# A change to a kernel

A Trainium2 kernel in Tile. Each change is traced through the code before it is run; then its result is given, and at the end why.

## The inputs

From the reference program:

~~~python
D_MODEL = 1024
BATCH = 1
SEQ = 512
DEPTH = 2
N_META = 16
MIX_WIDTH = D_MODEL
FOX_WIDTH = MIX_WIDTH // 2
RET_WIDTH = MIX_WIDTH - FOX_WIDTH
FOX_HEAD_DIM = 64
FOX_HEADS = FOX_WIDTH // FOX_HEAD_DIM
RET_HEADS = 4
RET_HEAD_DIM = RET_WIDTH // RET_HEADS
D_FF = -(-8 * D_MODEL // (3 * 256)) * 256
BLOCK_Q = 128
RET_CHUNK = 128
ROPE_BASE = 10000.0
EPS = 1e-6
FGATE_BIAS_MEAN = 3.0
RET_LOG_GAMMA = tuple(math.log(1.0 - 2.0 ** (-5 - h)) for h in range(RET_HEADS))
IN_SIZES = (FOX_WIDTH, FOX_WIDTH, FOX_WIDTH, FOX_HEADS, RET_WIDTH, RET_WIDTH, RET_WIDTH, RET_WIDTH)
IN_COLS = sum(IN_SIZES)
SPLIT_POINTS = tuple(int(v) for v in np.cumsum(IN_SIZES)[:-1])
kernel_name = "hymba_fox_retnet_hybrid"
_drawn_inputs = setup_inputs
def setup_inputs(seed: int = 0) -> dict:
    key = jax.random.key(seed)
    ks = jax.random.split(key, 12)
    f32 = jnp.float32
    x = jax.random.normal(ks[0], (BATCH, SEQ, D_MODEL), f32)
    meta_tokens = jax.random.normal(ks[1], (N_META, D_MODEL), f32)
    attn_norm = 1.0 + 0.02 * jax.random.normal(ks[2], (DEPTH, D_MODEL), f32)
    w_in = jax.random.normal(ks[3], (DEPTH, D_MODEL, IN_COLS), f32) * D_MODEL ** -0.5
    b_fgate = FGATE_BIAS_MEAN + 0.5 * jax.random.normal(ks[4], (DEPTH, FOX_HEADS), f32)
    ret_gn = 1.0 + 0.02 * jax.random.normal(ks[5], (DEPTH, RET_WIDTH), f32)
    w_out = jax.random.normal(ks[6], (DEPTH, MIX_WIDTH, D_MODEL), f32) * MIX_WIDTH ** -0.5
    ffn_norm = 1.0 + 0.02 * jax.random.normal(ks[7], (DEPTH, D_MODEL), f32)
    w_gate = jax.random.normal(ks[8], (DEPTH, D_MODEL, D_FF), f32) * D_MODEL ** -0.5
    w_up = jax.random.normal(ks[9], (DEPTH, D_MODEL, D_FF), f32) * D_MODEL ** -0.5
    w_down = jax.random.normal(ks[10], (DEPTH, D_FF, D_MODEL), f32) * D_FF ** -0.5
    final_norm = 1.0 + 0.02 * jax.random.normal(ks[11], (D_MODEL,), f32)
    return {"x": x, "meta_tokens": meta_tokens, "attn_norm": attn_norm, "w_in": w_in,
            "b_fgate": b_fgate, "ret_gn": ret_gn, "w_out": w_out, "ffn_norm": ffn_norm,
            "w_gate": w_gate, "w_up": w_up, "w_down": w_down, "final_norm": final_norm}
def setup_inputs(seed=0):
    import zlib
    import numpy as np
    out = dict(_drawn_inputs(seed))
    spreads = {}
    factors = {'ret_gn': 4.224, 'ffn_norm': 2.727, 'final_norm': 2.824}
    for name, (base, spread) in spreads.items():
        noise = np.random.default_rng([zlib.crc32(name.encode()), seed]).standard_normal(out[name].shape)
        drawn = base * np.exp(spread * noise) if base else spread * noise
        out[name] = __import__('jax').numpy.asarray(drawn.astype(out[name].dtype))
    for name, factor in factors.items():
        out[name] = (out[name] * factor).astype(out[name].dtype)
    return out
~~~

## The kernel

This version passes the check below. Parts that the changes do not touch are left out, as marked.

~~~python
import math
from contextlib import ExitStack
import numpy as np
import concourse.bass as bass
import concourse.tile as tile
from concourse import mybir
from concourse._compat import with_exitstack
F32 = mybir.dt.float32
F32R = mybir.dt.float32r
AF = mybir.ActivationFunctionType
ALU = mybir.AluOpType
D = 1024
NK = D // 128
SEQ = 512
META = 16
T = SEQ + META
DEPTH = 2
FH = 8
FP = FH // 2
RH = 4
DFF = 2816
NF = DFF // 128
ROUNDS = ((0, 2), (2, 6), (6, 10), (10, 14), (14, 18), (18, 22))
PLAIN = 2
SEVENTHS = (1, 2, 3, 4)
SEVEN = (0, 1, 2, 3)
HB = NK // 2
EPS = 1e-6
NBLK = SEQ // 128
TP = 128 * (NBLK + 1)
GAMMA = tuple(1.0 - 2.0 ** (-5 - h) for h in range(RH))
NEG = -1.0e30
HALF = T // 2
PSTEP = 416
UP = 1
LEAD = 14
@with_exitstack
def hybrid_kernel(ctx, tc, x_t, w_in, w_fl, w_out, w_gate, w_up, w_down, vecs, b_fg, rope, decay, mask, ident, out_t):
    nc = tc.nc
    const = ctx.enter_context(tc.tile_pool(name="const", bufs=1))
    state = ctx.enter_context(tc.tile_pool(name="state", bufs=1))
    wp = ctx.enter_context(tc.tile_pool(name="wp", bufs=2))
    tmp = ctx.enter_context(tc.tile_pool(name="tmp", bufs=2))
    h = [state.tile([128, T], F32, name=f"h{k}") for k in range(NK)]
    idt = const.tile([128, 128], F32, name="idt")
    msk = const.tile([128, T], F32, name="msk")
    pick = const.tile([32 + FH, FH], F32, name="pick")
    vec = const.tile([128, vecs.shape[1]], F32, name="vec")
    nc.scalar.dma_start(vec, vecs)
    bfg = const.tile([FH, DEPTH], F32, name="bfg")
    ones = const.tile([128, 128], F32R, name="ones")
    nc.vector.memset(ones.bitcast(F32), 1.0)
    wide = tmp.tile([128, T], F32R, name="wide", tag="sg", bufs=1)[:, 0:512]
    nc.vector.memset(wide.bitcast(F32), 1.0)
    epsc = const.tile([128, 1], F32, name="epsc")
    nc.vector.memset(epsc, EPS)
# ... lines 57 to 63 stand in the diff
        if side in phase:
            old, cm = phase.pop(side)
            cm.__exit__(None, None, None)
            phase.pop(old)
        if name:
            cm = tc.tile_pool(name=name, bufs=1, side=side, reuse_waits="tile")
            phase[side] = name, cm
            phase[name] = cm.__enter__()
    def enter_att(l):
        enter("att")
        enter("fox", "right")
        q_tiles[:] = [phase["fox"].tile([128, T], F32R, name=f"qo{s}") for s in range(2)]
        k_tiles[:] = [phase["fox"].tile([128, T], F32R, name=f"kc{s}") for s in range(2)]
        f_tiles[:] = [phase["fox"].tile([32 + FH, T], F32R, name="fs")]
        for s in range(2):
            rest = slice(64 * (1 - s), 64 * (2 - s))
            zero(l, k_tiles[s][rest].bitcast(F32))
            nc.gpsimd.memset(q_tiles[s][rest].bitcast(F32), 1.0)
        zero(l, f_tiles[0].bitcast(F32))
        p_tiles[:] = [phase["fox"].tile([128, PSTEP * NBLK + 128], F32, name="pr")]
        zero(l, ends(p_tiles[0])[96:128, :, META:2 * META])
        v_tiles[:] = [phase["fox"].tile([128, TP], F32, name=f"pd{i}") for i in range(2)]
        for t in v_tiles:
            zero(l, t[:, T:TP])
        t_tiles[:] = [phase["fox"].tile([128, NBLK + 1, T], F32R, name=f"pt{i}") for i in "hl"]
        for t in t_tiles:
            nc.gpsimd.memset(corners(t).bitcast(F32), 0.0)
        if l == 0:
            nc.gpsimd.memset(t_tiles[0][:, 4, 0:META].bitcast(F32), 0.0)
# ... lines 93 to 98 stand in the diff
    def ends(t):
        return t.rearrange("p (n c) -> p n c", c=2 * META)[:, 4::(PSTEP + 128) // (2 * META)]
    def corners(t):
        return t.rearrange("p j c -> p (j c)").rearrange("p (n c) -> p n c", c=META)[:, ::(T + 128) // META]
    def repeat(vt, c0, n, at):
        nc.scalar.copy(vt[:, at:at + 32 * n].rearrange("p (n c) -> p n c", c=32)[:, :, 0:META],
                       vt[:, c0:c0 + META].unsqueeze(1).broadcast_to([128, n, META]))
    def zero(l, t):
        nc.gpsimd.memset(t, 0.0)
    def take(lst, key):
        t = lst[rot[key] % len(lst)]
        rot[key] += 1
        return t
    def sv(t, real, p0=0, p1=128):
        if real:
            return t[p0:p1, META:T]
        return t[p0:p1, 0:T].rearrange("p (a b) -> p a b", a=2)
    def pv(ps, real, p0=0, p1=128):
        if real:
            return ps[p0:p1, 0, 0:SEQ]
        return ps[p0:p1, :, 0:HALF]
    def pieces(real):
        if real:
            return [(META, T)]
        return [(0, HALF), (HALF, T)]
    def vcol(c):
        return vec[:, c:c + 1]
    def split(hi, lo, src, pinned=False):
        return [pin(f, pinned).ins for f in (nc.scalar.copy(hi, src), nc.vector.tensor_sub(lo, src, hi.bitcast(F32)))]
    jobs = []
    later = set()
    def fetch(j):
        job = jobs[j]
        if "load" in job:
            job["load"]()
        elif "raw" not in job:
            n = job["src"].shape[1]
            job["raw"] = wp.tile([128, NK, 128], F32, name="raw", tag="raw", bufs=4)
            if j > 1:
                nc.sync.dma_start(job["raw"], job["src"]) if n == NK else \
                    nc.sync.dma_start(job["raw"][:, 0:n], job["src"])
    def slot(i):
        pool, n, size = (phase["ring"], f"f{i - 2}", HB) if i > 1 else (wp, f"{i}", NK)
        return [pool.tile([128, size, 128], F32R, name=p + n, tag=p + n, bufs=1) for p in ("whi", "wlo")]
    def wring():
        rot[""] += 1
        return slot((rot[""] - 1) % 2)
    def convert(j, upto=NK, pinned=False):
        if j >= len(jobs):
            return
        job = jobs[j]
        fetch(j)
        if "make" in job:
            if "w" not in job:
                n = job["n"]
                hi, lo = job["home"]() if "home" in job else slot(job["slot"])
                job["w"] = [(NK, hi, lo)]
                job["make"](hi[:, 0:n], lo[:, 0:n])
            return
        n = job["src"].shape[1]
        if "w" not in job:
            job["w"] = job["own"]() if job["own"] else \
                [(NK, *wring())]
            job["split"] = 0
        sub = nc.gpsimd.tensor_sub if job["pool"] else nc.vector.tensor_sub
        while job["split"] < min(n, upto):
            c0 = job["split"]
            c1 = min(n, c0 + (2 if j < 2 and c0 < 4 else 4))
            size, hi, lo = job["w"][c0 // job["w"][0][0]]
            o = c0 % size
            hi, lo = hi[:, o:o + c1 - c0], lo[:, o:o + c1 - c0]
            marks, after, before = job["after"] or (None, None, None)
            with tc.high_priority() if j == 5 else tc.issue_after(marks[after]) if after else ExitStack():
                pin(nc.scalar.copy(hi, job["raw"][:, c0:c1]), pinned)
            step = 1 if job["pool"] else c1 - c0
            with tc.issue_after(marks[before]) if before else ExitStack():
                for c in range(0, c1 - c0, step):
                    pin(sub(lo[:, c:c + step], job["raw"][:, c0 + c:c0 + c + step], hi[:, c:c + step].bitcast(F32)), pinned)
            job["split"] = c1
    def dense_steps(src, parts, pool=False, banks=False, ahead=(1, 4), own=None, wait=None, far=False, after=None):
        j = len(jobs)
        jobs.append({"src": src, "pool": pool, "own": own, "after": after})
        def chunk(k0, k, n, xs, cols, ps, done):
            def go():
                convert(j)
                if k == 0:
                    t = [psum_a() for _ in cols] if banks else psum()
# ... lines 186 to 197 left out
                for half, at_step in enumerate(ahead):
                    if k0 + k == at_step:
                        convert(j + 1, 4 * half + 4)
                        if far:
                            convert(j + 2, 4 * half + 4)
# ... lines 203 to 226 left out
    def banks(ffn):
        for cm in reversed(phase.pop("banks", [])):
# ... lines 229 to 231 left out
        phase["banks"] = cms = [tc.tile_pool(name=n, bufs=k, space=bass.MemoryType.PSUM, reuse_waits="tile") for n, k in (("psd", 2), ("psa", 4))]
        for n, cm in zip(("psd", "psa"), cms):
            phase[n] = cm.__enter__()
        rot.update(psd=0, psa=0, ffn=ffn)
    def bank_tile(key, n, i, shape):
        tag, bufs = key, n
# ... lines 238 to 242 left out
        return phase[key].tile([128, *shape], F32, name=tag, tag=tag, bufs=bufs)
    def psum(i=None):
        return bank_tile("psd", 2, i, (2, 512))
    def psum_a(i=None):
        return bank_tile("psa", 4, i, (512,))
    tags = {"tq": ("w", 4), "xsw": ("w", 4), "sq": ("w", 4), "sd": ("w", 4), "ol": ("w", 4), "z": ("w", 4),
            "z2": ("w", 4), "sqh": ("sqh", 1), "sql": ("sql", 1), "ge": ("nwt", 1), "r": ("w", 4),
            "sg": ("sg", 1), "R": ("R", 1), "nwt": ("nwt", 1), "ss": ("nwt", 1)}
    def tt(name, dt=F32):
        tag, bufs = tags[name]
        return tmp.tile([128, T], dt, name=name, tag=tag, bufs=bufs)
    def at(tag, dt=F32R, shape=(128, T), bufs=None):
        return phase["att"].tile(list(shape), dt, name=tag, tag=tag, bufs=bufs)
    def fft(tag, dt=F32R, shape=(128, T), bufs=None):
        return phase["ffn"].tile(list(shape), dt, name=tag, tag=tag, bufs=bufs)
    def col_parts(src, cols, pinned=False):
        c_all = slice(cols[0][0], cols[-1][1])
        sh = tt("sqh", F32R)
        sl = tt("sql", F32R)
        split(sh[:, c_all], sl[:, c_all], src[:, c_all], pinned)
        return sh, sl
    def first_rounding(st):
        c = slice(0, T)
        sh, sl = st["parts"] = tt("sqh", F32R), tt("sql", F32R)
        st["rounding"] = pin(nc.scalar.copy(sh[:, c], st["acc"][:, c])).ins
        pin(nc.vector.tensor_sub(sl[:, c], st["acc"][:, c], sh[:, c].bitcast(F32)))
    def col_rstd(parts, n, cols, rname, pinned=False, aside=False, mark=None):
        c_all = slice(cols[0][0], cols[-1][1])
        views = [psum_a()[:, 0:c1 - c0] for c0, c1 in cols]
# ... lines 272 to 274 left out
        with tc.high_priority():
            r = tt(rname)
            a = tt("nwt")
            for v, (c0, c1) in zip(views, cols):
                pin(nc.scalar.activation(r[:, c0:c1], v, AF.Ln, bias=epsc, scale=1.0 / n), pinned)
            if aside:
                t = tt("sq")
                for v, (c0, c1) in zip(views, cols):
                    nc.scalar.copy(t[:, c0:c1], v)
# ... lines 284 to 294 left out
    REAL = ((META, T),)
# ... lines 296 to 299 left out
    def scale_split(st, gcol, cols, then=None):
# ... lines 301 to 314 left out
    def squares(st, cols, pinned=False, att=True):
        c = slice(cols[0][0], cols[-1][1])
        acc = tt("ss")
        for k in range(NK):
# ... lines 319 to 322 left out
            else:
                sq = tt("sq")
# ... lines 325 to 327 left out
                with ExitStack() if att else tc.high_priority():
# ... lines 329 to 332 left out
        with ExitStack() if att else tc.high_priority():
            st["parts"] = col_parts(acc, cols)
    def rstd(st, cols, rname="R", pinned=False):
        st["R"] = col_rstd(st["parts"], D, cols, rname, pinned)
    def mix_tile(i):
        return at(f"mxh{i}"), at(f"mxl{i}")
# ... lines 339 to 343 left out
    def gate_weights(l, st, pinned=False):
        st["wf"] = [at(f"mx{p}2", shape=(128, HB, 128)) for p in "hl"]
# ... lines 346 to 348 left out
    def forget_gates(l, st):
# ... lines 350 to 352 left out
        else:
            for t, src in ((bfg, b_fg), (idt, ident), (msk[:, T - 128:T], mask)):
                nc.sync.dma_start(t, src)
            nc.vector.tensor_add(pick, idt[0:32 + FH, 0:FH], idt[0:32 + FH, 32:32 + FH])
        wf = st["wf"]
        psf = [psum_a() for _ in FULL]
# ... lines 359 to 363 left out
        z = tt("z")[0:FH]
        z2 = tt("z2")[0:FH]
        for ps, (c0, c1) in zip(psf, FULL):
            with ExitStack() if l else tc.high_priority():
                with ExitStack() if l else tc.issue_after(st["rounding"]):
                    nc.scalar.copy(z2[:, c0:c1], ps[32:32 + FH, 0:c1 - c0])
                nc.vector.tensor_add(z[:, c0:c1], ps[0:FH, 0:c1 - c0], z2[:, c0:c1])
        st["z"] = z
    def forget_sums(l, st):
        z = st["z"]
        z2 = tt("z2")[0:FH]
        with ExitStack() if l else tc.high_priority():
# ... lines 376 to 381 left out
            nc.scalar.copy(f_tiles[0][0:FH], z2)
            nc.vector.tensor_sub(f_tiles[0][32:32 + FH], z2, f_tiles[0][0:FH].bitcast(F32))
# ... lines 384 to 389 left out
    def transpose_into(src, offs):
        out = []
        for j0 in range(0, len(offs), 4):
            grp = offs[j0:j0 + 4]
            ps = psum_a()
            for j, o in enumerate(grp):
                nc.tensor.transpose(ps[:, 128 * j:128 * j + 128], src[:, o:o + 128], idt)
            out.append((j0, len(grp), ps[:, 0:128 * len(grp)].rearrange("p (j q) -> p j q", j=len(grp))))
        return out
    def fox_dense(l, g, ly, real, st):
        QC = REAL if real else FULL
        first = l + g == 0
        def q_done(ps):
            tq = ps if first else tt("tq")
            with tc.high_priority() if first else ExitStack():
                nc.vector.scalar_tensor_tensor(sv(tq, real), sv(ps, real) if first else pv(ps, real), RSC / 8.0, sv(ly["R"], real), ALU.mult, ALU.mult)
            st["q"] = []
            for s in range(2):
                t = at(f"qs{s}")
                a0, a1 = ROWS[s]
                b0, b1 = ROWS[1 - s]
                for o in (q_tiles[s], t):
                    nc.scalar.copy(sv(o, real, a0, a1), sv(tq, real, a0, a1))
                nc.vector.tensor_sub(sv(t, real, b0, b1), sv(tq, real, a0, a1), sv(q_tiles[s], real, a0, a1).bitcast(F32))
                st["q"].append((q_tiles[s], t))
        def k_done(ps):
            tk = ps if first else tt("tq")
            nc.vector.scalar_tensor_tensor(sv(tk, False), sv(ps, False) if first else pv(ps, False), RSC, sv(ly["R"], False), ALU.mult, ALU.mult)
            st["k"] = []
            for s in range(2):
                kc = k_tiles[s]
                kx = at(f"kx{s}")
                a0, a1 = ROWS[s]
                b0, b1 = ROWS[1 - s]
                nc.scalar.copy(kc[a0:a1, :], tk[a0:a1, :])
                nc.scalar.copy(kx[b0:b1, :], tk[a0:a1, :])
                nc.vector.tensor_sub(kx[a0:a1, :], tk[a0:a1, :], kc[a0:a1, :].bitcast(F32))
                hd = 2 * g + s
                own, of = kc[b0:b0 + 32 + FH, :], f_tiles[0].bitcast(F32)
                if g:
                    nc.gpsimd.tensor_scalar(own, of, pick[:, hd:hd + 1], 0.0, ALU.mult, ALU.add)
                elif s:
                    nc.scalar.activation(own, of, AF.Copy, scale=pick[:, hd:hd + 1])
                else:
                    with tc.high_priority():
                        nc.vector.tensor_scalar(own, of, pick[:, hd:hd + 1], 0.0, ALU.mult, ALU.add)
                st["k"].append((kc, kx))
        def v_done(ps):
            vt = v_tiles[0]
            for t, (c0, c1) in zip(ps, FULL):
                nc.vector.scalar_tensor_tensor(vt[:, c0:c1], t[:, 0:c1 - c0], RSC, ly["R"][:, c0:c1],
                                               ALU.mult, ALU.mult)
            repeat(vt, SEQ, 1, SEQ + 32)
            if not real:
                repeat(vt, 0, 2, SEQ + 64)
            st["vt"] = vt
        def own():
            return [(HB, *[at(f"mx{p}{i}", shape=(128, HB, 128)) for p in "hl"]) for i in range(2)]
        return [dense_steps(w_in[l, 3 * g + i], [(0, lambda k: ly["x"][k], NK, c, f)], g > 0 or (i == 2 and not first), i == 2,
                            ((), (6, 6))[i] if first and i < 2 else (1, 4), own if first and i == 2 else None, ly["wait"] if first and i < 2 else None)
                for i, (c, f) in enumerate(((QC, q_done), (FULL, k_done), (FULL, v_done)))]
    def fox_steps(g, st, ly, real):
        blocks = list(range(0 if real else -1, NBLK))
        todo = [(s, b) for s in range(2) for b in blocks]
        info = {}
        def values():
            st["v"] = [at(f"vv{s}", shape=(128, 5, 128)) for s in range(2)]
            for j0, n, p3 in transpose_into(st["vt"], KOFF):
                for s in range(2):
                    v = st["v"][s][:, j0:j0 + n]
                    a0, a1 = ROWS[s]
                    b0, b1 = ROWS[1 - s]
                    nc.scalar.copy(v[:, :, a0:a1], p3[:, :, a0:a1])
                    nc.vector.tensor_sub(v[:, :, b0:b1], p3[:, :, a0:a1], v[:, :, a0:a1].bitcast(F32))
            st["mt"] = at("mixt", F32)
        def span(b):
            nq = META if b < 0 else 128
            nk = META if b < 0 else META + 128 * (b + 1)
            return nq, nk, (0 if b < 0 else META + 128 * b)
        def scores(s, b):
            nq, nk, q0 = span(b)
            m0 = T - max(nk, 128)
            segs = FULL if nk == T else ((0, nk),)
            pt = take(pm_tiles, "pm") if b < 0 else p_tiles[0][:, PSTEP * b:PSTEP * b + nk]
            mins = []
            normalise()
            for c0, c1 in segs:
                sc = psum_a()
                for i, (qq, kk) in enumerate(zip(st["q"][s], st["k"][s])):
                    nc.tensor.matmul(sc[0:nq, 0:c1 - c0], qq[:, q0:q0 + nq], kk[:, c0:c1],
                                     start=(i == 0), stop=(i == 1))
                nm = tmp.tile([128, 1], F32, name="nmax", tag="nmax", bufs=6)
                with tc.high_priority():
                    nc.vector.tensor_tensor_reduce(pt[0:nq, c0:c1], sc[0:nq, 0:c1 - c0], msk[0:nq, m0 + c0:m0 + c1],
                                                   -1.0, 3.0e38, ALU.add, ALU.min, nm[0:nq])
                mins.append(nm)
            nmax = mins[0]
            if len(mins) > 1:
                nc.vector.tensor_tensor(nmax, mins[0], mins[1], ALU.min)
# ... lines 489 to 497 stand in the diff
            if b == blocks[-1]:
                st["ends"] = at("pe", F32, (32, NBLK, 32), 2)
                nc.vector.transpose(st["ends"], ends(p_tiles[0])[96:128])
# ... lines 501 to 510 stand in the diff
                nc.vector.reciprocal(rs, rs)
                nc.vector.tensor_scalar_mul(pr, pr, rs)
        def turn(s, b):
            nq, nk, q0 = span(b)
            pth, ptl = t_tiles
            if (s, b) == todo[-2]:
                normalise()
            if b < 0:
                e = at("pm", F32, (128, 32))[64:96]
                nc.vector.transpose(e, info[s, b])
                nc.scalar.copy(pth[64:64 + META, 4, 0:META], e[0:META, 0:META])
                nc.vector.tensor_sub(pth[96:96 + META, 4, 0:META], e[0:META, 0:META], pth[64:64 + META, 4, 0:META].bitcast(F32))
                return
            for j0, n, p3 in transpose_into(info[s, b], [128 * j for j in range(b + 1)]):
                split(pth[:, j0:j0 + n, q0:q0 + nq], ptl[:, j0:j0 + n, q0:q0 + nq], p3[:, :, 0:nq])
            if b == blocks[-1]:
                e = st["ends"][0:META, :, 32 - META:32]
                nc.scalar.copy(corners(pth)[0:META, 1:], e)
                nc.vector.tensor_sub(corners(ptl)[0:META, 1:4], e[:, 0:3], corners(pth)[0:META, 1:4].bitcast(F32))
                nc.vector.tensor_sub(pth[32:32 + META, 4, SEQ:T], e[:, 3], pth[0:META, 4, SEQ:T].bitcast(F32))
        def product(s):
            mt, v, pt = st["mt"], st["v"][s], t_tiles
            a0, a1 = ROWS[s]
            b0, b1 = ROWS[1 - s]
            ol = tt("ol")
            if not real:
                po = psum_a()
                nc.tensor.matmul(po[:, 0:META], v[:, 4, :], pt[0][:, 4, 0:META], start=True, stop=True)
                with tc.high_priority():
                    nc.scalar.copy(ol[a0:a1, 0:META], po[b0:b1, 0:META])
                    nc.vector.tensor_add(mt[a0:a1, 0:META], po[a0:a1, 0:META], ol[a0:a1, 0:META])
            po = psum_a()
            for j in range(5):
                c0 = max(0, KOFF[j] - META)
                for i, pp in enumerate(pt if j < 4 else pt[:1]):
                    nc.tensor.matmul(po[:, c0:SEQ], v[:, j, :], pp[:, j, META + c0:T],
                                     start=(j == 0 and i == 0), stop=(j == 4))
            with tc.high_priority():
# ... lines 549 to 558 stand in the diff
        steps = []
        n = len(todo)
        lag = 3
        for i in range(n + lag):
            if i < n:
                steps.append(lambda a=todo[i]: scores(*a))
            if i == 1:
                steps.append(values)
            if i >= lag:
                s, b = todo[i - lag]
                if s == 1 and b == blocks[0]:
                    steps.append(late(lambda: product(0)))
                steps.append(lambda a=(s, b): turn(*a))
        steps.append(lambda: product(1))
        cut = len(steps) - lag - 1
        return steps[:cut], steps[cut:]
    KOFF = (0, 128, 256, 384, SEQ)
    KLEN = (128, 128, 128, 128, META)
    def ret_dense(l, hd, ly, real, st, which, other):
        QC = REAL if real else FULL
        def rope_done(nm, rl):
            def go(ps):
                xsw = tt("xsw")
                nc.scalar.copy(sv(xsw, rl, 0, 64), pv(ps, rl, 64, 128))
                nc.scalar.copy(sv(xsw, rl, 64, 128), pv(ps, rl, 0, 64))
                nc.vector.tensor_mul(sv(xsw, rl), sv(xsw, rl), sv(ly["sr"], rl))
                t1 = tt("tq")
                nc.vector.tensor_mul(sv(t1, rl), pv(ps, rl), sv(ly["cr"], rl))
                nc.vector.tensor_add(sv(t1, rl), sv(t1, rl), sv(xsw, rl))
                th = at(nm + "h")
                tl = at(nm + "l")
                split(sv(th, rl), sv(tl, rl), sv(t1, rl))
                st[nm] = (th, tl)
            return go
        def v_done(ps):
            vr = v_tiles[1]
            nc.vector.scalar_tensor_tensor(sv(vr, False), pv(ps, False), RSC, sv(ly["R"], False), ALU.mult, ALU.mult)
            repeat(vr, SEQ, 2, SEQ + 32)
            st["vr"] = vr
        def g_done(ps):
            sg = tt("sg")
            nc.vector.scalar_tensor_tensor(sv(sg, real), pv(ps, real), RSC, sv(ly["R"], real), ALU.mult, ALU.mult)
            st["sg"] = sg
            if hd > 1:
                with tc.issue_after(other["rounded"]) if hd == 2 else ExitStack():
                    silu(sv(sg, real), LOGS)
                return
            u, v = sv(tt("ge"), real), sv(at("gr", F32), real)
            x = sv(sg, real)
            nc.vector.tensor_scalar_max(u, x, -80.0)
            nc.scalar.activation(u, u, AF.Exp, scale=-1.0)
            nc.scalar.activation(v, u, AF.Ln, bias=onec)
            nc.scalar.activation(v, v, AF.Exp, scale=-1.0)
            st["open"] = u, v, x
        base = 3 * FP + 4 * hd
        job = {"q": (0, QC, rope_done("rq", real)), "k": (1, FULL, rope_done("rk", False)),
               "v": (2, FULL, v_done), "g": (3, QC, g_done)}
        return sum([dense_steps(w_in[l, base + job[c][0]], [(0, lambda k: ly["x"][k], NK, job[c][1], job[c][2])], True)
                    for c in which], [])
    def ret_steps(l, hd, st, real):
        QC = REAL if real else FULL
        qlo = META if real else 0
        kept = {}
        def values():
            vh = at("rvh", shape=(128, 5, 128))
            vl = at("rvl", shape=(128, 5, 128))
            mean = tmp.tile([128, 5, 1], F32, name="mean", tag="mean")
            for j0, n, p3 in transpose_into(st["vr"], KOFF):
                c = tt("sq")[:, 0:128 * n].rearrange("p (j d) -> p j d", j=n)
                mn = mean[:, j0:j0 + n]
                with tc.high_priority():
                    nc.vector.tensor_reduce(mn, p3, axis=mybir.AxisListType.X, op=ALU.add)
                    nc.vector.scalar_tensor_tensor(c, mn.broadcast_to([128, n, 128]), -1.0 / 128.0, p3, ALU.mult, ALU.add)
                if j0 < 4:
                    split(vh[:, j0:j0 + n], vl[:, j0:j0 + n], c)
                else:
                    nc.scalar.copy(vh[0:64, 4], c[0:64, 0])
                    nc.scalar.copy(vl[64:128, 4], c[64:128, 0])
                    nc.vector.tensor_sub(vh[64:128, 4], c[64:128, 0], vl[64:128, 4].bitcast(F32))
            st["rv"] = (vh, vl)
        def q_start(j):
            return max(qlo, KOFF[j] if j < 4 else SEQ)
        def scores(grp):
            if grp[0] == 0:
                dec = at("dec", F32, (128, T), 1)
# ... lines 644 to 647 left out
            sd = tt("sd")
# ... lines 649 to 651 left out
            for j in grp:
# ... lines 653 to 656 left out
                for c0, c1 in (((0, HALF), (HALF, n)) if n > 512 else ((0, n),)):
                    if ps is None or n > 512:
                        ps = psum_a()
# ... lines 660 to 669 left out
            sh = at("rsh", bufs=3)
            sl = at("rsl", bufs=3)
            full = used if kn == 128 else used - n
            with tc.high_priority() if hd == RH - 1 and grp[0] == 2 else ExitStack():
                st["rounded"] = nc.scalar.copy(sh[:, 0:full], sd[:, 0:full]).ins
                nc.vector.tensor_sub(sl[:, 0:full], sd[:, 0:full], sh[:, 0:full].bitcast(F32))
            if full < used:
                e = end_tiles[hd % 2]
                d4 = sd[0:kn, full:used]
                nc.scalar.copy(e[0:kn], d4)
                nc.vector.tensor_sub(e[32:32 + kn], d4, e[0:kn].bitcast(F32))
                nc.scalar.copy(e[64:64 + kn], d4)
                kept["e"] = e
            kept["t", grp[0]] = (sh, sl)
        def product(grp):
            vh, vl = st["rv"]
            if grp[0] == 0:
                st["po"] = psum_a()
                st["d"] = at("d", F32, bufs=2)
            po, d = st["po"], st["d"]
            for j in grp:
                used, g0 = kept[j]
                q0 = q_start(j)
                qa = max(q0, META)
                sh, sl = kept["t", g0]
                if j == 4:
                    nc.tensor.matmul(po[:, SEQ - META:SEQ], vh[:, 4, :], kept["e"], start=False, stop=True)
                else:
                    for i, (a, b) in enumerate(((vh, sh), (vh, sl), (vl, sh))):
                        nc.tensor.matmul(po[:, qa - META:SEQ], a[:, j, :], b[:, used + qa - q0:used + T - q0],
                                         start=(j == 0 and i == 0), stop=False)
                if j == 0 and not real:
                    pm = psum_a()
                    for i, (a, b) in enumerate(((vh, sh), (vh, sl), (vl, sh))):
                        nc.tensor.matmul(pm[:, 0:META], a[:, 0, :], b[:, 0:META], start=(i == 0), stop=(i == 2))
                    nc.scalar.copy(d[:, 0:META], pm[:, 0:META])
                if j == 4:
                    nc.scalar.copy(d[:, META:T], po)
                    sq = tt("sq")
                    if hd == RH - 1:
                        sh, sl = tt("sqh", F32R), tt("sql", F32R)
# ... lines 711 to 727 left out
        def head_norm():
            d = st["d"]
            r = col_rstd(st["parts"], 128, QC, "r", aside=hd == 2 and not real, mark=st)
            gn = tmp.tile([128, 1], F32, name="gn", tag="gn")
# ... lines 732 to 740 left out
    def add_h(m, real, after=None):
# ... lines 742 to 751 left out
    def out_proj(l, rnd, mix, real, after=None):
        cols = REAL if real else FULL
        xs = lambda k: mix[k]["mix"]
        def spent(m2):
            tags = {1: ("qs0", "qs1", "kx0", "kx1"), 2: ("rqh", "rql", "rkh", "rkl")}[m2]
            return lambda: [(HB, *[at(t, shape=(128, HB, 128)) for t in tags[2 * i:2 * i + 2]]) for i in range(2)]
# ... lines 758 to 760 left out
    def ffn(l, st, real, last):
        QC = REAL if real else FULL
        t0 = META if real else 0
# ... lines 764 to 767 left out
        held = []
# ... lines 769 to 773 left out
        def g_done(f):
            def go(ps):
                sg = tt("sg")
# ... lines 777 to 785 left out
        def u_done(f):
            def go(ps):
                u = tt("tq")
# ... lines 789 to 795 left out
        def x_forms(k):
            def go():
# ... lines 798 to 800 left out
                sc = two(tt("z"))
# ... lines 802 to 858 left out
        def splits(hi, lo, src):
            nc.scalar.copy(hi, src)
# ... lines 861 to 900 left out
        def fourth_form(r, k):
            if k == 0:
                forms[r] = [tt("sqh", F32R), tt("sql", F32R)]
# ... lines 904 to 911 left out
        class Pair:
# ... lines 913 to 943 left out
            def bank(self, n):
                def go():
                    if n not in self.t:
# ... lines 947 to 949 left out
                        else:
                            self.t[n] = psum_a(spare(n in (2, 4)))
                    return self.t[n]
                return go
            def move(self, n, back):
                def go():
# ... lines 956 to 960 left out
                    with tc.high_priority():
                        nc.scalar.copy(o, v) if back else nc.scalar.copy(v, o)
# ... lines 963 to 980 left out
        class Unit:
# ... lines 982 to 991 left out
            def load(self):
                if "a" not in self.t:
                    for n, src, pool, tag, bufs in (("a", w_gate, wp, "raw", 4), ("b", w_up, phase["ffn"], "fraw", 2)):
# ... lines 995 to 1025 left out
            def bank(self, n):
                def go():
                    if n not in self.t:
                        if "order" not in st:
                            st["order"], st["zy"] = [rot["psa"] + i for i in range(4)], rot["psd"]
                        if n == "x":
                            self.t["x"] = psum_a(st["order"][self.f % 2])
# ... lines 1033 to 1037 left out
            def keep(self, i):
                def go():
                    z, y, x = (self.bank(n)()[:, 0:w] for n in "zyx")
                    with tc.high_priority():
                        if i == 0:
                            nc.scalar.copy(z, x)
                        elif i == 1:
                            self.t["e"] = fft("e", F32, (128, 272), 2)[:, 0:w]
                            nc.scalar.copy(self.t["e"], y)
# ... lines 1047 to 1051 left out
            def gated(self):
                sg = self.t["sg"] = tt("sg")
# ... lines 1054 to 1057 left out
                u = self.t["u"] = tt("tq")
# ... lines 1059 to 1079 left out
            def rows(self):
# ... lines 1081 to 1112 left out
        def quarter(j, p, f0, i, col):
            t = {}
            o = two(h[2 * p + i])[:, col]
            def bank():
                if not t:
                    t[0] = psum_a(spare(col))
                return t[0]
            def move(back):
                def go():
                    v = bank()[:, 0:w]
                    with tc.high_priority():
                        nc.scalar.copy(o, v) if back else nc.scalar.copy(v, o)
# ... lines 1125 to 1129 left out
        def down(j, m, f0, f1):
# ... lines 1131 to 1133 left out
            def chunk(k):
                def go():
                    if k == 0:
                        ps.append([psum_a() for _ in HC] if banks else psum())
# ... lines 1138 to 1164 left out
        for r, (f0, f1) in enumerate(ROUNDS):
            for f in range(f0, f1):
# ... lines 1167 to 1169 left out
                    steps += dense_steps(w_gate[l, f], [(0, xs, NK, QC, g_done(f) if f else held.append)], banks=f == 1, own=apart if f else own, far=f == 1, after=st["after"][2 * f])
                    steps += dense_steps(w_up[l, f], [(0, xs, NK, QC, u_done(f))], far=f == 0, after=st["after"][1 + 2 * f])
# ... lines 1172 to 1182 left out
                y, x2, x3, y2, x4 = u.rows()
# ... lines 1184 to 1210 left out
        else:
# ... lines 1212 to 1228 left out
            for c0, c1 in (PA, PB):
                for m in range(NK):
                    ps = []
                    def bank(ps=ps, m=m, c0=c0):
                        if not ps:
# ... lines 1234 to 1237 left out
                            else:
                                ps.append(psum_a())
# ... lines 1240 to 1248 left out
            def square_b(m):
                if m == 0:
                    t, t2 = (fft("S", F32, (128, 4, w), 2) for _ in range(2))
                    fin["one"] = [t[:, i, 0:nb] for i in range(3)]
                    fin["acc"], fin["rb"], fin["tb"] = (t2[:, i, 0:nb] for i in range(3))
                    d = fin["acc"]
                elif m < NK - 3:
                    fin["sq", m] = d = tt("sq")[:, 0:nb]
# ... lines 1257 to 1261 left out
            def out(y, r, k, c0, c1):
                pair = r.unsqueeze(1).broadcast_to([128, 2, c1 - c0])
                pin(nc.vector.tensor_mul(y, y, pair))
                nc.sync.dma_start(out_t[k:k + 2, :, c0 - META:c1 - META].rearrange("k p c -> p k c"), y)
            def out_a(k):
                out(fin["ya"][k // HB][:, k % HB:k % HB + 2], fin["ra"], k, *PA)
            def out_b(k):
                out(fin["yb"][:, k:k + 2], fin["rb"], k, *PB)
            def root(r, v):
                pin(nc.scalar.activation(r, v, AF.Abs_reciprocal_sqrt, bias=epsc, scale=1.0 / D))
            def newton(i, r, v, a):
                if i == 0:
                    pin(nc.scalar.activation(a, r, AF.Square) if r is fin.get("rb") else nc.vector.tensor_mul(a, r, r))
# ... lines 1275 to 1278 left out
            def sums(v, parts):
                for i, t in enumerate(parts):
                    nc.tensor.matmul(v, ones if t.dtype == F32R else ones.bitcast(F32), t, start=(i == 0), stop=(i == len(parts) - 1))
            def after_a():
                fin["ya"] = [fft(f"th{i}", F32, (128, HB, na)) for i in range(2)]
                fin["yb"] = fft("tl0", F32, (128, NK, nb))
                acc = tt("ss")
                for m in range(NK):
                    sq = tt("sq") if m else acc
# ... lines 1288 to 1291 left out
                hi, lo = tt("sqh", F32R), tt("sql", F32R)
                nc.scalar.copy(hi[:, ca], acc[:, ca])
# ... lines 1294 to 1300 left out
            def after_2():
                fin["va"] = psum_a()[:, 0:na]
                sums(fin["va"], fin["a"][0:2])
# ... lines 1304 to 1324 left out
            def after_7():
                square_b(7)
                v = psum_a()[:, 0:nb]
                sums(v, [fin["one"][0], fin["acc"]] + fin["one"][1:])
# ... lines 1329 to 1332 left out
                root(fin["rb"], v)
                newton(0, fin["rb"], v, fin["tb"])
                scale_b(4, 5, 6, 7)
                for i in range(1, 3):
                    newton(i, fin["rb"], v, fin["tb"])
# ... lines 1338 to 1351 left out
    def layer(l):
# ... lines 1353 to 1357 left out
        def ropes():
            for i, n in enumerate(("cr", "sr")):
                t = at(n, F32)
# ... lines 1361 to 1371 left out
        def start():
            if l == 0:
                idle = psum_a()
# ... lines 1375 to 1409 left out
        def aside():
            for i, (ps, done) in enumerate(ly["wait"]):
                t = tt("tq")
                pin(nc.scalar.copy(sv(t, False), pv(ps, False)))
# ... lines 1414 to 1418 left out
        sums = [lambda: forget_sums(l, ly)]
        plan = [lambda: banks(False), lambda: enter_att(l), start]
        if l == 0:
            plan += [lambda: squares(ly, FULL, True, False)] + qk[:-2] + [first_parts] + gates + qk[-2:] + stats + [aside] + sums + [scaled] * 2
        else:
            plan += [lambda: squares(ly, FULL)] + q[:7] + stats + q[7:] + gates + sums + k
# ... lines 1425 to 1471 left out
def kernel(x, meta_tokens, attn_norm, w_in, b_fgate, ret_gn, w_out, ffn_norm, w_gate, w_up, w_down, final_norm):
# ... lines 1473 to 1516 left out
    args.append(nc.dram_tensor("out_t", (NK, 128, SEQ), F32, kind="ExternalOutput").ap())
# ... lines 1518 to 1521 left out
    return np.ascontiguousarray(o.reshape(D, SEQ).T).reshape(1, SEQ, D)
~~~

## The check

Each version is built for the chip and then run in the instruction-level simulator with its race detector on. The run must end, and the outputs must be finite and agree with the reference within bounds. A version can fail by a data race, a semaphore race, a deadlock, NaN or inf, wrong values, a read of memory that it has not written, or a refusal by the build. The simulator fills memory that was never written with NaN and refuses most reads of bytes that still belong to an earlier tile. Tile gives a tile its slot at its first write; tiles of one tag take their slots in the order in which the code first writes them, while other ready work may be reordered; a deadlock over slots is found when the kernel is built. The race detector takes semaphore waits and drains, with what follows from them, as order. Queue order serves between TensorE's matmuls and transposes, except in the row-tile case below; on another engine it does not order a compute instruction's write after an earlier compute instruction's read, whatever the distance. It also counts as data races, when nothing orders them, two engines on one PSUM bank and 32-partition quadrant, reads included; two matmuls from different row tiles of one tiling mode into one bank and quadrant; and two Pool instructions in which different Q7 cores both read or both write the same 16 partitions, the cores being counted from each operand's start partition. A wait on an engine's compute instruction covers its earlier compute instructions. Most reads of SBUF or PSUM bytes last written under another tensor's name are refused, padding included.

## Change 1, to the kernel above

~~~diff
--- before.py
+++ after.py
@@ -57,7 +57,7 @@
     onec = const.tile([128, 1], F32, name="onec")
     nc.vector.memset(onec, 1.0)
     nc.gpsimd.memset(msk[:, 0:T - 128], 0.0)
-    p_tiles, t_tiles, pm_tiles, v_tiles, end_tiles, q_tiles, k_tiles, f_tiles = [], [], [], [], [], [], [], []
+    p_tiles, t_tiles, pm_tiles, v_tiles, end_tiles, q_tiles, k_tiles, f_tiles, sum_tiles = [], [], [], [], [], [], [], [], []
     rot = {"pm": 0, "": 0}
     phase = {}
     def enter(name, side="left"):
@@ -93,6 +93,8 @@
         pm_tiles[:] = [phase["att"].tile([32, 32], F32, name=f"pm{i}") for i in range(2)] if l == 0 else []
         for t in pm_tiles:
             zero(l, t)
+        sum_tiles[:] = [phase["att"].tile([128, 32], F32, name="sm")]
+        zero(l, sum_tiles[0])
         end_tiles[:] = [phase["att"].tile([128, META], F32R, name=f"re{i}") for i in range(2)]
         for t in end_tiles:
             zero(l, t.bitcast(F32))
@@ -489,9 +491,7 @@
             if b < 0:
                 rsum = tmp.tile([META, 1], F32, name="rsum", tag="rsum", bufs=4)
             else:
-                if (s, b) == (0, 0):
-                    st["sums"] = tmp.tile([128, NBLK, 2], F32, name="sums", tag="sums")
-                rsum = st["sums"][:, b, s:s + 1]
+                rsum = sum_tiles[0][:, NBLK * s + b:NBLK * s + b + 1]
             pr = pt[0:nq, 0:nk]
             nc.scalar.activation(pr, pr, AF.Exp, bias=nmax[0:nq], scale=-1.0, accum_out=rsum)
             info[s, b] = pt
@@ -501,10 +501,15 @@
             if b < 0:
                 info["open"] = (pr, rsum)
             elif (s, b) == todo[-1]:
-                nc.vector.reciprocal(st["sums"], st["sums"])
-                st["rows"] = tt("tq")
-                nc.scalar.copy(st["rows"][:, 0:SEQ].rearrange("p (b s d) -> p b s d", b=NBLK, s=2),
-                               st["sums"].unsqueeze(3).broadcast_to([128, NBLK, 2, 64]))
+                sums = sum_tiles[0]
+                nc.vector.reciprocal(sums[:, 0:2 * NBLK], sums[:, 0:2 * NBLK])
+                rows = at("sr", F32, (32, 128))
+                for q in range(0, 128, 32):
+                    nc.vector.transpose(rows[:, q:q + 32], sums[q:q + 32])
+                st["rows"] = at("sb", F32, (128, SEQ))
+                for half in range(2):
+                    nc.scalar.dma_start(st["rows"][64 * half:64 * half + 64].rearrange("d (b t) -> d b t", b=NBLK),
+                                        rows[NBLK * half:NBLK * half + NBLK].partition_broadcast(64))
         def normalise():
             if "open" in info:
                 pr, rs = info.pop("open")
@@ -549,10 +554,7 @@
                 nc.scalar.copy(ol[a0:a1, META:T], po[b0:b1, :])
                 nc.vector.tensor_add(mt[a0:a1, META:T], po[a0:a1, :], ol[a0:a1, META:T])
             if s == 1:
-                rb = psum_a()
-                for b in range(NBLK):
-                    nc.tensor.transpose(rb[:, 128 * b:128 * b + 128], st["rows"][:, 128 * b:128 * b + 128], idt)
-                nc.vector.tensor_mul(mt[:, META:T], rb, mt[:, META:T])
+                nc.vector.tensor_mul(mt[:, META:T], st["rows"], mt[:, META:T])
                 mh, ml = mix_tile(2 * (g % 2))
                 split(sv(mh, real), sv(ml, real), sv(mt, real))
                 st["mix"] = (mh, ml)
~~~

### Trace

1. The diff, hunk by hunk.
 - Hunk 1 adds the list `sum_tiles`.
 - Hunk 2 allocates `sm`, [128, 32] F32, in pool `att` each layer and zeroes it on Pool.
 - Hunk 3 points the exp row sums at column `NBLK * s + b` of `sm` instead of a `tmp` tile.
 - Hunk 4 inverts columns 0 to 7 and turns `sm` in four 32×32 DVE transposes into `rows = at("sr", F32, (32, 128))`. Two Activation-queue DMAs then fill `st["rows"] = at("sb", F32, (128, SEQ))`.
 - Hunk 5 drops one `psum_a()` and four PE transposes, and multiplies `mt` by `st["rows"]`.

2. Are the `sm` indices right? NBLK = 4. Trip (0,0) writes column 0, (0,3) column 3, (1,0) column 4, and (1,3) column 7. The reciprocal covers 0:8, exactly the written columns. Columns 8 to 31 hold the zeros of `zero(l, sum_tiles[0])`, so the transposes read no unwritten byte. Blocks with b < 0 keep their own `rsum`. The accumulator output replaces its target: the old `sums` tile was never zeroed. The indexing is sound.

3. Do the transposes put the values in the right place? For q = 32, `sums[32:64]` goes to `rows[:, 32:64]`, so rows[c, t] = sums[t, c]. Row 4s+b holds the 128 reciprocals of head s, block b. Half 0 takes rows 0:4 for partitions 0:64, and half 1 takes rows 4:8 for 64:128. `ROWS` is not printed, but the old copy also put s in 64-wide column halves, s = 0 first. The layout agrees.

4. Is the DMA source legal? `rows[0:4].partition_broadcast(64)` has shape [64, 4, 128]. The leading dimension has step 0, and the second steps whole partitions of an SBUF tile. The Trainium skill's DMA page says that an SBUF-side pattern whose non-leading dimension steps whole partitions builds and runs, but the DGE takes the partition from dim 0 only and applies later steps inside that partition's row. By that warning only b = 0 of each half would be right, and b = 1 to 3 would read other bytes. How the simulator treats this source is not shown by the code. It stays a possible fault, met only if the program gets as far as running.

5. Are the tags new? `sb` and `sm` do not appear elsewhere in the printed lines. `sr` does: `ropes()` has `for i, n in enumerate(("cr", "sr")): t = at(n, F32)`. That is the same helper, the same pool `phase["att"]` and the same tag. `at` has `bufs=None`, and `enter` opens the pool with `bufs=1`. So the (128, T) rope table and the (32, 128) `rows` share one single slot.

6. Is the rope table dead when `rows` is first written? The printed readers are in `rope_done`: `nc.vector.tensor_mul(sv(xsw, rl), sv(xsw, rl), sv(ly["sr"], rl))`, for q and k of every retention head. They read `ly["sr"]`, one entry in the layer's dictionary. In the rope path no factor R is applied, while v and g multiply by `ly["R"]`, so `cr` and `sr` appear to carry R and to be made once per layer. The remaining lines of `ropes` and the plan that orders heads are left out.

7. Which order of groups do the printed lines show? Fox groups and retention heads alternate by rounds. Fox mixes go to `mix_tile(2 * (g % 2))`, tiles 0 and 2, and `out_proj(l, rnd, mix, ...)` consumes four mixes per round. So fox 0 and 1 with two retention heads form round 0, and fox 2 and 3 with heads 2 and 3 form round 1. Fox 0 writes `rows` in the (1, 3) score step, while the rope multiplies of at least heads 2 and 3 stand later in the code.

8. The slot by hand. `ly["sr"]` holds the only `sr` slot. Tile releases it after all of its accessors, the multiply for k of head 3 included. `rows` of fox 0 asks for the slot at `nc.vector.transpose(rows[:, 0:32], ...)`, so that transpose waits for head 3. The question becomes whether head 3 can get there without `rows`.

9. Following what waits on `rows` of fox 0:
 - `st["rows"]` waits, so the final multiply of `mt`, `mh`/`ml` and round 0 of `out_proj` wait.
 - `sum_tiles[0]` is one tile, so the exps of fox 1 writing column 0 wait for fox 0's transposes to have read it. After them wait fox 1's normalise, `transpose_into` and `product`.
 - `product` of fox 1 takes `ol = tt("ol")` in tag `w`, 4 buffers, shared with `xsw`, `tq`, `sd`, `z`. First writes within a tag keep code order, so an `xsw` of head 2, which belongs to the next round, comes behind that `ol`.
 - Fox 1's transposes take `psum_a()` banks from four; later `psum_a` users queue behind them. Retention scores use these banks too, and `rqh`/`rkh` free up only after scores.

10. The circle closes: rope multiplies of heads 2 and 3 wait for tag `w` (and `rqh`, which `spent(2)` also lends to `out_proj`), those wait for fox 1 and round 0, these wait for `rows` of fox 0, and `rows` waits for those same multiplies to release `sr`. Could reordering by the scheduler save it? It moves ready work only, and none of these becomes ready. A second DVE queue position does not matter, since the wait is for a slot.

11. Remaining places. Hunk 5's multiply now reads SBUF `st["rows"]` and SBUF `mt`, both starting at partition 0, so no quadrant hazard. The removed bank takes its transposes and waits along with it; `psum_a` rotation is relative, so no index breaks. Growth in `att` is 128 B for `sm` and 2048 B for `sb` per partition; `rows` hides in the larger `sr` slot. The total cannot be formed. `sb` is reused by fox 1 after fox 0's multiply, an ordinary release.

12. Weighing: the collision on tag `sr` comes first, because slot deadlocks are found while the kernel is built. The partition-stepping DMA source of step 4 could give wrong values or a refused read, but only after a successful build. The left-out plan is the uncertainty: the cycle needs rope readers after fox 0, which the round structure supports. Forecast: the build is expected to report a deadlock over the single `sr` slot.

Verdict before the run: it deadlocks (chance of passing: 6 in 100).

### Result

The version deadlocked.

~~~text
DeadlockException: Deadlock detected!
Tile sr_980 (needed by I-981, InstStreamTranspose from kernel.py::508) is waiting for a slot of tag 'sr' (without tag= or offset=, a tile's tag is its name) of pool 'att' (bufs=1); all of that tag's slots are held by sr_535.
Tile dec_3153 (needed by I-3154, InstDMACopy from kernel.py::646) is waiting for a slot of tag 'dec' (without tag= or offset=, a tile's tag is its name) of pool 'att' (bufs=1); all of that tag's slots are held by dec_1847.
Tile gn_3854 (needed by I-3855, InstTensorScalarPtr from kernel.py::734) is waiting for a slot of tag 'gn' (without tag= or offset=, a tile's tag is its name) of pool 'tmp' (bufs=2); all of that tag's slots are held by gn_2105, gn_3462.
Tile whi0_1606 (needed by I-1608, InstTensorCopy from kernel.py::174) is waiting for a slot of tag 'whi0' (without tag= or offset=, a tile's tag is its name) of pool 'wp' (bufs=1); all of that tag's slots are held by whi0_1374.
Tile whi1_1716 (needed by I-1718, InstTensorCopy from kernel.py::174) is waiting for a slot of tag 'whi1' (without tag= or offset=, a tile's tag is its name) of pool 'wp' (bufs=1); all of that tag's slots are held by whi1_1477.
Tile raw_2126 (needed by I-2127, InstDMACopy from kernel.py::140) is waiting for a slot of tag 'raw' (without tag= or offset=, a tile's tag is its name) of pool 'wp' (bufs=4); all of that tag's slots are held by raw_1604, raw_1714, raw_1838, raw_2007.
If the tiles on a line above must be live at the same time, raise bufs= for their tag or give some of them another tag.
  line 1520, in kernel: with tile.TileContext(nc) as tc:
~~~

## Trying a fix

Steps 5 and 8 found it: `sr_980`, first written by transpose I-981 at line 508, needs the only `sr` slot in `att`, held by `sr_535`, likely the rope table. `rows` needs another slot; step 4's partition-stepping DMA source is mended too.

~~~diff
--- before.py
+++ after.py
@@ -504,11 +504,12 @@
                 sums = sum_tiles[0]
                 nc.vector.reciprocal(sums[:, 0:2 * NBLK], sums[:, 0:2 * NBLK])
-                rows = at("sr", F32, (32, 128))
+                rows = at("pe", F32, (32, 128), 2)
                 for q in range(0, 128, 32):
                     nc.vector.transpose(rows[:, q:q + 32], sums[q:q + 32])
                 st["rows"] = at("sb", F32, (128, SEQ))
-                for half in range(2):
-                    nc.scalar.dma_start(st["rows"][64 * half:64 * half + 64].rearrange("d (b t) -> d b t", b=NBLK),
-                                        rows[NBLK * half:NBLK * half + NBLK].partition_broadcast(64))
+                for r in range(2 * NBLK):
+                    half, blk = divmod(r, NBLK)
+                    nc.scalar.dma_start(st["rows"][64 * half:64 * half + 64].rearrange("d (b t) -> d b t", b=NBLK)[:, blk:blk + 1],
+                                        rows[r:r + 1].partition_broadcast(64))
         def normalise():
             if "open" in info:
~~~

Tag `pe` has two 512-byte slots, exactly the size of `rows`, so no space is added. The slot wanted held head 0's `ends`, last read in `turn(0, 3)`, which precedes the `(1, 3)` scores. Each of eight DMAs now reads one partition, so no later dimension steps partitions. The risks are the simulator's handling of a zero-step SBUF source, and left-out users of `pe` or of the shifted PSUM rotation. A pass is more likely than not. Chance of passing: 70 in 100.

The patched version was refused by the build.

~~~text
AssertionError: AP partition dimension must have nonzero step
  line 1521, in kernel: with tile.TileContext(nc) as tc:
~~~

### A second try, on top of the first

The first try removed the `sr` wait: no deadlock is reported, and another fault now shows. Change 1's broadcast source also had a zero leading step, so the deadlock likely hid this refusal; the try fell short by keeping that form. `rows[r:r + 1].partition_broadcast(64)` puts a dimension of step 0 and count 64 before the tile's own partition dimension. For an SBUF operand, dim 0 is the partition dimension, and the build requires its step to be nonzero. Splitting the DMA by row cured only the later partition step. A repair must give the broadcast a source without partitions. Eight rows written to a DRAM tile and read back as [64, 4, 128] supply that, while the PSUM bank and the PE transposes stay removed.

~~~diff
--- before.py
+++ after.py
@@ -39,4 +39,5 @@
     nc = tc.nc
     const = ctx.enter_context(tc.tile_pool(name="const", bufs=1))
+    bounce = ctx.enter_context(tc.tile_pool(name="bounce", bufs=2, space=bass.MemoryType.DRAM))
     state = ctx.enter_context(tc.tile_pool(name="state", bufs=1))
     wp = ctx.enter_context(tc.tile_pool(name="wp", bufs=2))
@@ -508,8 +509,9 @@
                     nc.vector.transpose(rows[:, q:q + 32], sums[q:q + 32])
                 st["rows"] = at("sb", F32, (128, SEQ))
-                for r in range(2 * NBLK):
-                    half, blk = divmod(r, NBLK)
-                    nc.scalar.dma_start(st["rows"][64 * half:64 * half + 64].rearrange("d (b t) -> d b t", b=NBLK)[:, blk:blk + 1],
-                                        rows[r:r + 1].partition_broadcast(64))
+                hop = bounce.tile([2 * NBLK, 128], F32, name="hop")
+                nc.scalar.dma_start(hop, rows[0:2 * NBLK])
+                for half in range(2):
+                    nc.scalar.dma_start(st["rows"][64 * half:64 * half + 64].rearrange("d (b t) -> d b t", b=NBLK),
+                                        hop[NBLK * half:NBLK * half + NBLK].partition_broadcast(64))
         def normalise():
             if "open" in info:
~~~

The store reads eight SBUF partitions with a plain row step, and both loads broadcast from DRAM, where a repeated source is legal. Tile makes the loads wait for the store. No SBUF is added. The open risks are the DRAM pool's handling of this small tile, and left-out lines that depend on `pe` or on the PSUM rotation. These keep the chance short of certain. Chance of passing: 74 in 100.

The patched version passed the check.

The pass confirms that with `rows` off tag `sr` and the broadcast read from DRAM the program builds and agrees; not run on a chip. The patch cures both faults and gives up the direct SBUF broadcast: both loads wait for a store. The DRAM source was not run with `rows` still on `sr`, nor the new tag with change 1's two loads. "A repair must give the broadcast a source without partitions" is too strong: the message asks only for a nonzero partition step.

## Why change 1 failed

Tile gives a tile its slot at its first write, and a tag with one buffer gives its slot again only after the last use of the tile that holds it. Before change 1 the printed lines put only the table of `ropes()` under `sr`, and the row sums lived in `tmp`. The message does not print the edges that close the circle.

The second fault has a rule of its own, given by the build: the partition dimension of an SBUF access pattern must have a nonzero step. `partition_broadcast(64)` on an SBUF tile puts a step of 0 in front, where the partition belongs. On a DRAM tile the leading dimension is no partition, and a DMA source may repeat, as the Trainium skill's DMA page says. Before change 1 the row values were copied with a broadcast along the free dimension and turned by PE transposes, so no such source existed.

On a chip. The build stops while the instructions are being ordered, so no program exists and nothing reaches a chip.

The trace in hindsight. Steps 5 and 8 decided the deadlock: one `sr` slot, wanted by two tiles. The message does not confirm step 10's links: neither tag `w` nor `rqh` is listed as waiting. Steps 7, 9 and 10 rested partly on the left-out plan. Step 9 shows no direct wait of fox 1's `normalise` for `sm`: `info["open"]` is set only for b < 0, and that block has its own `rsum`.

Step 4 noted the leading step of 0 but sought the fault in the later dimension, and it expected one "only if the program gets as far as running". Step 12 says the same with "only after a successful build". The first try's run shows the build itself refusing a zero leading step, which change 1's source also had. The later step over whole partitions was never run; the patched version lacks it on the SBUF side, since the read with a repeat now steps over rows of a DRAM tile.

To carry over. When a change allocates a tile under a tag, search every allocation of that tag in the same pool, those naming tags from a loop tuple included, and count the tag's buffers. Then check whether the last use of the tile whose slot is wanted has to wait for work that needs the new tile. For a DMA that broadcasts from SBUF, read the step of dimension 0 first, then those of the later ones.
